# One step of a convolution, attention, pooling and feed-forward hybrid model

A Trainium2 kernel in Tile, and a series of changes to it. Each change is traced through the code, then its result is given.

The kernel runs a 512-token prompt and 8 × 8 sample tokens through a convolution module, cross-attention, pooling and feed-forward stages, with matrix products built from fp16 high and low halves. One large SBUF tile is cut by hand into fixed regions (`G0`, `T0`, `HT0`, `X0`) and 2048-word weight slots handed out by `slot()` and returned by `release()`. In `conv_module`, `pair(p)` fills channel group `p` of `PE_`, and the jobs in `PLAN` convolve it on VectorE or on ScalarE with GpSimd into `CT`. `prefix_s` and `fresh_s` build the sample part in `CTs`, then `ln_a` and `ln_b` normalise and feed the output projection. No waits are written by hand: overlapping reads and writes, taken in code order, become dependencies and semaphore waits.

## The inputs

The reference program's inputs, by name, type and shape:

~~~text
x_prompt: float32 [1, 512, 1024]
x_sample: float32 [8, 8, 1024]
mem_prompt: float32 [1, 256, 1024]
state_conv: float32 [1, 8, 30, 1024]
state_pool: float32 [1, 8, 15, 1024]
state_ffn: float32 [2, 8, 2, 5632]
cache_mem_k: float32 [2, 8, 256, 4, 256]
cache_mem_v: float32 [2, 8, 256, 4, 256]
norm_gains: float32 [2, 7, 1024]
a_w_in: float32 [1, 1024, 2048]
a_b_in: float32 [1, 2048]
a_w_dw: float32 [1, 31, 1024]
a_b_dw: float32 [1, 1024]
a_ln_g: float32 [1, 1024]
a_ln_b: float32 [1, 1024]
a_w_out: float32 [1, 1024, 1024]
a_b_out: float32 [1, 1024]
p_w_group: float32 [1, 4, 256, 256]
p_scale: float32 [1, 1024]
c_w_q: float32 [2, 1024, 1024]
c_w_kv: float32 [2, 1024, 2048]
c_w_o: float32 [2, 1024, 1024]
f_w_up: float32 [2, 1024, 5632]
f_w_dw: float32 [2, 3, 5632]
f_b_dw: float32 [2, 5632]
f_w_down: float32 [2, 2816, 1024]
~~~

## The kernel

This version passes the check below. Parts that the changes do not touch are left out, as marked.

~~~python
from collections import deque
from contextlib import ExitStack
import concourse.bass as bass
import concourse.tile as tile
from concourse import mybir
from concourse.masks import make_identity
F32 = mybir.dt.float32
F16 = mybir.dt.float16
AF = mybir.ActivationFunctionType
ALU = mybir.AluOpType
AX = mybir.AxisListType
D = 1024
SEQ = 512
NB = 8
NS = 8
TS = NB * NS
CW = 31
NMEM = 256
NH = 4
DFF = 2816
NFF = DFF // 128
POOLW = (2, 4, 8, 16)
PP = 15
RMS_EPS = 1e-6
LN_EPS = 1e-5
WS = 64.0
IWS = 1.0 / WS
GS = 8.0
PSC = 4096.0
EXT = 594
TAPN = 592
class Rot:
    def __init__(self, items):
        self.items, self.i = items, -1
    def __call__(self):
        self.i = (self.i + 1) % len(self.items)
        return self.items[self.i]
class Step:
    def __init__(self, tc, ctx, ins, outs):
        self.tc, self.nc, self.A, self.O = tc, tc.nc, ins, outs
        nw = 53200
        sb = ctx.enter_context(tc.tile_pool(name="sb", bufs=1))
        ps = ctx.enter_context(tc.tile_pool(name="ps", bufs=1, space=bass.MemoryType.PSUM))
        dr = ctx.enter_context(tc.tile_pool(name="dr", bufs=1, space=bass.MemoryType.DRAM))
        self.M = sb.tile([128, nw], F32, name="mem")
        self.P = ps.tile([128, 4096], F32, name="psum")
        self.KVD = dr.tile([2, 2, 2, 128, D], F32, name="kvd")
        off = 0
        def take(n):
            nonlocal off
            o, off = off, off + n
            return o
# ... lines 53 to 79 left out
    def f(self, off, n, P=128):
        return self.M[:P, off:off + n]
    def h(self, off, n16, P=128):
        return self.M[:P, off:off + n16 // 2].bitcast(F16)
    def bank(self, b, n=512, P=128):
        return self.P[:P, b * 512:b * 512 + n]
    def sc(self, n=1):
        i = self.small()
        if i + n > 88:
            self.small.i = n - 1
            i = 0
        else:
            self.small.i = i + n - 1
        return self.f(self.SM0 + i, n)
    def slot(self, key=None):
        if key and self.lent and key[0] in ("K", "V") and key[2] in self.lent_to:
            return self.lent.pop(0)
        if key and key[0] == "kv" and self.spare:
            return self.spare.popleft()
        assert self.free, "no slot"
        return self.free.popleft()
    def slot_off(self, s):
        if s >= 100:
            return s
        return self.R0 + 2048 * s
    def release(self, s):
        if s < 100:
            self.free.append(s)
        elif s in self.spares:
            self.spare.append(s)
    def mm(self, out, a, b, start, stop):
        self.nc.tensor.matmul(out, a, b, start=start, stop=stop)
    def tr(self, out, in_):
        P = in_.shape[0]
        self.nc.tensor.matmul(out, in_, self.ident[:P, :P], is_transpose=True, start=True, stop=True)
    def cp(self, out, in_, scale=1.0):
        self.nc.scalar.activation(out, in_, AF.Copy, scale=scale)
    def lo(self, out, src, hi, scale=1.0):
        self.nc.vector.scalar_tensor_tensor(out, src, scale, hi, op0=ALU.mult, op1=ALU.subtract)
    def build_units(self):
        A = self.A
        units = []
        def ws(name, w):
            v = w.rearrange("(k p) n -> p k n", p=128)
            def add(tag, c0):
                units.append(((name, tag), [v[:, 0:4, c0:c0 + 256], v[:, 4:8, c0:c0 + 256]], WS, None))
            return add
        def nat(name, w, nk):
            v = w.rearrange("(k p) n -> p k n", p=128)
            for j in range(nk // 2):
                units.append(((name, j), [v[:, 2 * j, :], v[:, 2 * j + 1, :]], WS, None))
        add = ws("in", A["a_w_in"][0])
        def kv(l, n):
            v = A["c_w_kv"][l].rearrange("(k p) n -> p k n", p=128)
            for g in range(2):
                units.append((("kv", l, n, g),
                              [v[:, 4 * g:4 * g + 2, n * 512:n * 512 + 512],
                               v[:, 4 * g + 2:4 * g + 4, n * 512:n * 512 + 512]], *((1.0, "R") if l == 0 else (WS, None))))
# ... lines 138 to 153 left out
            def smp(nm, src, b):
                v = src[l, b].rearrange("(t p) h d -> t p (h d)", p=128)
                units.append(((nm, l, b), [v[0], v[1]], 1.0, "T" if nm == "K" else None))
# ... lines 157 to 174 left out
    def emit_dma(self, upto):
        while self.n_dma < min(upto, 2 * len(self.units)):
            u, half = divmod(self.n_dma, 2)
            src = self.units[u][1][half]
            if self.units[u][3] == "R":
                if u not in self.direct:
                    return
                dst = self.f(self.direct[u] + half * 1024, 1024)
            else:
                self.rawat[self.n_dma] = self.rawq()
                dst = self.f(self.RAW0 + self.rawat[self.n_dma] * 1024, 1024)
            if len(src.shape) == 3:
                dst = dst.rearrange("p (a b) -> p a b", a=src.shape[1])
            elif len(src.shape) == 4:
                dst = dst.rearrange("p (a b c) -> p a b c", a=src.shape[1], b=src.shape[2])
            self.nc.sync.dma_start(dst, src)
            self.n_dma += 1
    def convert_next(self, off):
# ... lines 193 to 204 left out
        for half in range(2):
            n = 2 * self.n_cv + half
            self.emit_dma(n + 1)
            raw = self.f(self.RAW0 + self.rawat[n] * 1024, 1024)
            if kind is None:
                hi = self.h(off + half * 512, 1024)
                lo = self.h(off + 1024 + half * 512, 1024)
                self.cp(hi, raw, scale)
                if key[0] == "V" and (key[2], half) in self.VPOOL:
                    self.nc.gpsimd.tensor_tensor(lo, raw, hi, op=ALU.subtract)
                else:
                    self.lo(lo, raw, hi, scale)
            else:
                v = self.h(off, 4096).rearrange("p (s c m) -> p s c m", s=2, c=8)
                self.split_T(raw, 128, *[v[:, i, :, half * 128:half * 128 + 128] for i in range(2)])
            self.emit_dma(n + 1 + self.ahead(n))
        self.n_cv += 1
        return key
    def ahead(self, n):
        m = n + 1 + self.NRAW
        for u in range((n + 1) // 2, min(m // 2 + 1, len(self.units))):
            key = self.units[u][0]
            if key[0] in ("K", "V") and key[2] == "P" and not self.kv_done[key[1]]:
                return max(0, 2 * u - (n + 1))
        return self.NRAW
    def pump(self, n=1):
        while n > 0 and self.n_cv < len(self.units):
            key = self.units[self.n_cv][0]
            if not self.free and not (key[0] == "kv" and self.spare) and not (self.lent and key[0] in ("K", "V") and key[2] in self.lent_to):
                return
            s = self.slot(key)
            self.have[self.convert_next(self.slot_off(s))] = s
            n -= 1
    def get(self, key):
        while key not in self.have:
            s = self.slot(self.units[self.n_cv][0])
            self.have[self.convert_next(self.slot_off(s))] = s
        return self.slot_off(self.have[key])
    def drop(self, key):
        self.release(self.have.pop(key))
    def gain(self, ap, o=None):
        if o is None:
            o = self.GAIN0 + self.gq() * D
        g = self.f(o, D)
        self.nc.sync.dma_start(g, ap.partition_broadcast(128))
        return g
    def rstd(self, ms, P, eps):
        a, r = self.sc(), self.sc()
        self.nc.gpsimd.tensor_scalar(a[:P], ms, 1.0, eps, op0=ALU.mult, op1=ALU.add)
        self.nc.gpsimd.tensor_tensor(r[:P], a[:P], self.mhalf[:P], op=ALU.pow)
        return r[:P]
    def post_norm(self, src, t, P, scale, g, tmp, add=None):
        x = self.f(self.X0 + t * D, D, P)
        tmp = tmp[:P]
        ms = self.sc()[:P]
        self.nc.scalar.activation(tmp, src, AF.Square, scale=1.0 / 32, accum_out=ms)
        r = self.rstd(ms, P, RMS_EPS * scale * scale)
        self.nc.vector.scalar_tensor_tensor(tmp, src, r, g[:P], op0=ALU.mult, op1=ALU.mult)
        (add or self.nc.vector).tensor_tensor(x, x, tmp, op=ALU.add)
    def pre_norm(self, x, P, g, h0):
        h0 = h0[:P]
        ms = self.sc()[:P]
        self.nc.scalar.activation(h0, x, AF.Square, scale=1.0 / 32, accum_out=ms)
        r = self.rstd(ms, P, RMS_EPS)
        self.nc.vector.scalar_tensor_tensor(h0, x, r, g[:P], op0=ALU.mult, op1=ALU.mult)
    def split_T(self, h0, P, hi, lo):
        for q in range(2):
            t = self.bank(self.trb()).rearrange("p (c m) -> p c m", c=4)
            for j in range(4):
                c = q * 4 + j
                self.tr(t[:, j, :P], h0[:P, c * 128:(c + 1) * 128])
            hh = hi[:, q * 4:q * 4 + 4]
            self.cp(hh, t[:, :, :P])
            self.nc.vector.tensor_tensor(lo[:, q * 4:q * 4 + 4], t[:, :, :P], hh, op=ALU.subtract)
    def split_D(self, src, o, dst):
        hi, lo = self.h(o, 1024), self.h(o + 512, 1024)
        self.cp(hi, src)
        self.nc.vector.tensor_tensor(lo, src, hi, op=ALU.subtract)
        self.nc.sync.dma_start_transpose(out=dst[0], in_=hi)
        self.nc.sync.dma_start_transpose(out=dst[1], in_=lo)
    def HT(self):
        return self.h(self.HT0, 8192).rearrange("p (c s m) -> p c s m", c=8, s=2)
    def HTs(self):
        return self.h(self.HT0 + 4096, 1024).rearrange("p (c s m) -> p c s m", c=8, s=2)
    def ht_views(self, t):
        if t < 4:
            v = self.HT()[:, :, :, t * 128:(t + 1) * 128]
        else:
            v = self.HTs()
        return v[:, :, 0, :], v[:, :, 1, :]
    def ws_prompt(self, out, off, c0, m0=0, m1=512):
        hi = self.h(off, 2048).rearrange("p (k n) -> p k n", k=8)
        lo = self.h(off + 1024, 2048).rearrange("p (k n) -> p k n", k=8)
        H = self.HT()
        o = out[:, m0:m1]
        for k in range(8):
            self.mm(o, hi[:, k, c0:c0 + 128], H[:, k, 0, m0:m1], k == 0, False)
            self.mm(o, hi[:, k, c0:c0 + 128], H[:, k, 1, m0:m1], False, False)
            self.mm(o, lo[:, k, c0:c0 + 128], H[:, k, 0, m0:m1], False, k == 7)
    def ws_sample(self, out, off, c0):
        hi = self.h(off, 2048).rearrange("p (k n) -> p k n", k=8)
        lo = self.h(off + 1024, 2048).rearrange("p (k n) -> p k n", k=8)
        H = self.HTs()
        for k in range(8):
            self.mm(out, hi[:, k, c0:c0 + 128], H[:, k, 0], k == 0, False)
            self.mm(out, hi[:, k, c0:c0 + 128], H[:, k, 1], False, False)
            self.mm(out, lo[:, k, c0:c0 + 128], H[:, k, 0], False, k == 7)
    def ws_both(self, outp, outs, off, c0):
        hi = self.h(off, 2048).rearrange("p (k n) -> p k n", k=8)
        lo = self.h(off + 1024, 2048).rearrange("p (k n) -> p k n", k=8)
        H, S = self.HT(), self.HTs()
# ... lines 316 to 324 left out
    def nat_w(self, off, kk):
        return (self.h(off + kk * 512, 1024), self.h(off + 1024 + kk * 512, 1024))
    def nat_prompt(self, acc, act, woff, nk, hook=None):
        for k in range(nk):
            if k == nk - 1 and hook:
# ... lines 330 to 338 left out
            for n in range(2):
                self.mm(acc[:, n * 512:n * 512 + 512], a, wh[:, n * 512:n * 512 + 512], False, en)
    def nat_last(self, acc, act, woff, nk, half):
        for n in range(2):
            c = slice(n * 512, n * 512 + 512)
# ... lines 344 to 349 left out
            half(n)
    def nat_sample(self, acc, act, woff, nk, order=None, hooks=None):
        order = order or list(range(nk))
        for i, k in enumerate(order):
# ... lines 354 to 362 left out
    def fold(self, acc, tmp, out):
        self.cp(tmp[:64], acc[64:128])
        self.nc.vector.tensor_tensor(out[:64], acc[:64], tmp[:64], op=ALU.add)
    def natural_stage(self, act_p, act_s, woff, nk, chain, fin, tmps, pre=None, post=None,
                      order=None, hooks=None):
        hook = None
        for t in range(4):
            if pre:
                pre(t)
            acc = self.bank(self.acc(), 1024)
            self.nat_prompt(acc, lambda k, s: act_p(t, k, s), woff, nk, hook)
            chain(t, 128, acc)
            hook = (lambda t=t: fin(t))
            if post:
                post(t)
        if pre:
            pre(4)
        acc = self.bank(self.acc(), 1024)
        if hooks:
            hooks = {i: (lambda n=n: hook() if n == "fin3" else n()) for i, n in hooks.items()}
        self.nat_sample(acc, act_s, woff, nk, order, hooks)
        self.fold(acc, tmps[0], tmps[1])
        return hook, (lambda: chain(4, 64, tmps[1][:64])), (lambda: fin(4))
    def q_fin(self, h0, bufs):
        def fin(t):
            hi, lo = self.ht_views(t)
            if t < self.NFD:
                self.split_D(h0, bufs(), (hi, lo))
            else:
                self.split_T(h0, 128 if t < 4 else TS, hi, lo)
        return fin
    def start(self):
# ... lines 395 to 398 left out
        def later(*a):
            todo.append(a)
        st = self.slot()
        so = self.slot_off(st)
        r0 = 0
        for nm, n in (("a_b_in", 16), ("a_b_dw", 8), ("a_ln_g", 8), ("a_ln_b", 8)):
# ... lines 405 to 422 left out
            later(self.f(o, 128)[:44], A["f_b_dw"][l].rearrange("(c p) -> c p", p=128))
            blocks2.append((o, 44))
        def load_x(t):
            nc.sync.dma_start(self.f(self.X0 + t * D, D), A["x_prompt"][0, t * 128:(t + 1) * 128, :])
        for o in self.SORD:
            if o == "g":
                g0 = self.gain(A["norm_gains"][0, 0])
            elif o == "w":
                self.emit_dma(self.n_dma + 1)
            elif o == "C":
                self.cst = self.slot()
                cso = self.slot_off(self.cst)
                for i in range(2):
                    nc.sync.dma_start(self.f(cso + i * D, D)[:120],
                                      A["state_conv"][0, i * 4:i * 4 + 4].rearrange("b r d -> (b r) d"))
            elif o == "4":
                nc.sync.dma_start(self.f(self.X0 + 4 * D, D, TS), A["x_sample"].rearrange("b s d -> (b s) d"))
            else:
                load_x(int(o))
        for a in todo:
            nc.sync.dma_start(*a)
        self.ident = self.f(self.ID0, 128)
        make_identity(nc, self.ident)
        self.mhalf = self.f(self.SM0 + 88, 1)
        nc.gpsimd.memset(self.mhalf, -0.5)
        self.psc = self.f(self.SM0 + 89, 1)
        nc.gpsimd.memset(self.psc, PSC)
        self.b_in = lambda c: self.f(self.PA0 + c, 1)
        self.b_dw = lambda c: self.f(self.PA0 + 16 + c, 1)
        self.ln_g = lambda c: self.f(self.PA0 + 24 + c, 1)
        self.ln_b = lambda c: self.f(self.PA0 + 32 + c, 1)
        self.w_dw = lambda k, c: self.f(self.PA0 + 40 + k * 8 + c, 1)
        self.w_dw4 = lambda k, c: self.f(self.PA0 + 40 + k * 8 + c, 4)
        self.b_dw4 = lambda c: self.f(self.PA0 + 16 + c, 4)
        h0 = [self.f(self.T0 + i * D, D) for i in range(4)]
        h0.append(self.f(self.ST0, D))
        self.trb = Rot([4, 5, 6, 7])
        def fin(t):
            hi, lo = self.ht_views(t)
            self.split_T(h0[t], 128 if t < 4 else TS, hi, lo)
        for t in range(5):
            P = 128 if t < 4 else TS
            self.pre_norm(self.f(self.X0 + t * D, D, P), P, g0, h0[t])
            fin(t)
        for bl, dst, n in ((blocks, self.PA0, 304), (blocks2, self.PF0, 352)):
            tb = self.bank(self.trb())
            c = 0
            for o, m in bl:
                self.tr(tb[:, c:c + m], self.f(o, 128)[:m])
                c += m
            self.cp(self.f(dst, n), tb[:, :n])
        self.release(st)
    def fw(self, l, k, c):
        return self.f(self.PF0 + l * 176 + k * 44 + c, 1)
    def fb(self, l, c):
        return self.f(self.PF0 + l * 176 + 132 + c, 1)
    def mem_load(self):
        self.ms = self.slot()
        mo = self.slot_off(self.ms)
        for t in range(2):
            self.nc.sync.dma_start(self.f(mo + t * D, D), self.A["mem_prompt"][0, t * 128:(t + 1) * 128, :])
    def mem_turn(self):
# ... lines 485 to 499 left out
        for q in range(4):
# ... lines 501 to 505 left out
            for j in range(2):
# ... lines 507 to 510 left out
                nc.vector.scalar_tensor_tensor(v1[:, c, 1], tb[:, j], g, v1[:, c, 0], op0=ALU.mult,
                                               op1=ALU.subtract)
        self.release(self.ms)
    def mem_r(self, l, t):
        return self.f(self.SM0 + 90 + 2 * l + t, 1)
    def kv_part(self, l, n):
        nc = self.nc
        s, v = self.mts[l]
        o = self.f(self.slot_off(self.kvs) + (n % 2) * 1024, 1024).rearrange("p (t n) -> p t n", t=2)
        for t in range(2):
            acc = self.bank(self.kvb())
            ts = slice(t * 128, t * 128 + 128)
            for k in range(8):
# ... lines 524 to 531 left out
                self.mm(acc, v[:, k, 1, ts], wh, False, k == 7)
            self.cp(o[:, t], acc, self.mem_r(l, t))
        self.drop(("kv", l, n, 0))
        self.drop(("kv", l, n, 1))
        dst = self.O[5 + n // 2][l, 0].rearrange("(t p) h d -> p t (h d)", p=128)
        nc.sync.dma_start(dst[:, :, n % 2 * 512:n % 2 * 512 + 512], o)
        kd = self.KVD[l, n // 2].rearrange("t p n -> p t n")
        nc.sync.dma_start(kd[:, :, n % 2 * 512:n % 2 * 512 + 512], o)
        if n == 3:
            self.kv_done[l] = True
            self.release(s)
            if l == 1:
                self.release(self.kvs)
    LATE = 100
    ASEQ = "P0 S0 P1 S1 S2 T0 P2 S3 T1 S4 P3 V0 S5 T2 S6 S7"
    QP = ((0, 0, 0, 2, 1, 1, 1, 1, 2, 1, 1, 1, 2), (2, 1, 1, 1, 1, 0, 0, 0, 2, 1, 1, 1, 2))
    ES = (1,)
    SORD = "0gw1w23C4w"
    PB = 2
    QG = ()
    HK = (8, 14, 20)
    KG = ((1, 0), (1, 1), (2, 0), (2, 1), (3, 0), (3, 1))
    KGC = 6
    BLK = ((0, 512),)
    SMA = ()
    SMP = ()
    XA = ()
    XO = ()
    VPOOL = ()
    NFD = 4
    LT = (0, 1)
    SPV = ((0, 1), (2, 3, 4, 5), (6, 7), ())
    VP = 2
    GATE = ()
    TD = ""
    SP = (0,) * 8
    CP = (1,) * 5
    KV_TAIL = 4
    POOL_PROD = ()
    LATE_S = 20
    DK = 4
    S_ACT = 2
    FRESH_DVE = False
    PLAN = {0: (("d", 0),), 1: (("p", 1),), 2: (("d", 2),), 3: (("p", 3),), 4: (("d", 4),), 5: (("p", 5),),
            6: (("d", 6),), 7: (("d", 7),)}
    def conv_module(self, l):
        nc, A = self.nc, self.A
        PE_ = self.f(self.G0, 8 * 606).rearrange("p (c n) -> p c n", c=8)
        SE_ = self.f(self.G0 + 4848, 8 * 304).rearrange("p (c b n) -> p c b n", c=8, b=8)
        CT = self.f(self.G0 + 8576, 4096).rearrange("p (c n) -> p c n", c=8)
        CTs = self.f(self.G0 + 8064, 512).rearrange("p (c n) -> p c n", c=8)
        CMP = PE_[:, :, 542:606]
        nc.gpsimd.memset(PE_[:, :, 0:30], 0.0)
        self.mts = {}
        self.kvb = Rot([0, 1, 2, 3])
        self.trb = Rot([6])
        pbanks = Rot([self.bank(5), self.bank(7)])
        pslot = self.slot()
        po = self.slot_off(pslot)
        prods = Rot([self.f(po + i * 512, 512) for i in range(4)]
                    + [self.f(self.T0 + 3328, 512), self.f(self.T0 + 3840, 512)])
        sprod_at = (self.ST0, self.ST0 + 512, self.T0 + 2304, self.T0 + 2816)
        n0s = [self.f(o, D) for o in (self.G0 + 4848, self.G0 + 5872, po, po + D, self.G0 + 4848)]
        sprods = Rot([self.f(o, 512) for o in sprod_at])
        def conv_dve(cs):
            bk = [pbanks() for _ in cs]
            for b, c in zip(bk, cs):
                nc.vector.tensor_scalar(b, PE_[:, c, 0:512], self.w_dw(0, c), self.b_dw(c), op0=ALU.mult, op1=ALU.add)
            for k in range(1, CW):
                for b, c in zip(bk, cs):
                    o = b if k < CW - 1 else CT[:, c]
                    nc.vector.scalar_tensor_tensor(o, PE_[:, c, k:k + 512], self.w_dw(k, c), b,
                                                   op0=ALU.mult, op1=ALU.add)
        def conv_pool(c):
            if c in self.POOL_PROD:
                nc.gpsimd.tensor_scalar(CT[:, c], PE_[:, c, 0:512], self.w_dw(0, c), self.b_dw(c),
                                        op0=ALU.mult, op1=ALU.add)
            else:
                nc.scalar.activation(CT[:, c], PE_[:, c, 0:512], AF.Identity, scale=self.w_dw(0, c), bias=self.b_dw(c))
            for k in range(1, CW):
                pr = prods()
                if c in self.POOL_PROD:
                    nc.gpsimd.tensor_scalar(pr, PE_[:, c, k:k + 512], self.w_dw(k, c), 1.0, op0=ALU.mult, op1=ALU.mult)
                else:
                    self.cp(pr, PE_[:, c, k:k + 512], self.w_dw(k, c))
                nc.gpsimd.tensor_tensor(CT[:, c], CT[:, c], pr, op=ALU.add)
        sv = CTs.rearrange("p c (b s) -> p c b s", b=8)
        def w8(k, n):
            return self.f(self.PA0 + 40 + k * 8, 8).unsqueeze(2).unsqueeze(3).to_broadcast([128, 8, 8, n])
        def prefix_s(ks):
            for k in ks:
                n = min(8, 30 - k)
                pr = sprods().rearrange("p (c b s) -> p c b s", c=8, b=8)[:, :, :, :n]
                a = self.S_ACT
                nc.vector.tensor_tensor(pr[:, a:], SE_[:, a:, :, k:k + n], w8(k, n)[:, a:], op=ALU.mult)
                for c in range(a):
                    self.cp(pr[:, c], SE_[:, c, :, k:k + n], self.w_dw(k, c))
                if k == 0:
                    b = self.f(self.PA0 + 16, 8).unsqueeze(2).unsqueeze(3).to_broadcast([128, 8, 8, 8])
                    nc.gpsimd.tensor_tensor(sv, pr, b, op=ALU.add)
                else:
                    nc.gpsimd.tensor_tensor(sv[:, :, :, :n], sv[:, :, :, :n], pr, op=ALU.add)
        def fresh_s():
            new = CMP.rearrange("p c (b s) -> p c b s", b=8)
            for k in range(CW - 8, CW):
                n = 30 - k
                v = sprods().rearrange("p (c b s) -> p c b s", c=8, b=8)[:, :, :, n:]
                nc.vector.tensor_tensor(v, new[:, :, :, :8 - n], w8(k, 8 - n), op=ALU.mult)
                nc.vector.tensor_tensor(sv[:, :, :, n:], sv[:, :, :, n:], v, op=ALU.add)
        KIND = {"d": lambda *c: conv_dve(c), "p": conv_pool}
        def pair(p):
            j, c0 = p // 2, (p % 2) * 128
            acc = self.bank(2 * (p % self.PB), 1024)
            sm = self.bank(4)[:, (p % 2) * 128:(p % 2) * 128 + 128]
            og = self.get(("in", ("g", j)))
            if p == 0:
                for m0, m1 in self.BLK:
                    self.ws_prompt(acc[:, 512:1024], og, c0, m0, m1)
                self.ws_sample(sm[:, 64:128], og, c0)
            else:
                self.ws_both(acc[:, 512:1024], sm[:, 64:128], og, c0)
            oa = self.get(("in", ("a", j)))
            self.ws_both(acc[:, 0:512], sm[:, 0:64], oa, c0)
            if p % 2:
                self.drop(("in", ("a", j)))
                self.drop(("in", ("g", j)))
            ua = self.f(self.T0 + (p % 2) * 1152, 576)
            sg = self.f(self.T0 + (p % 2) * 1152 + 576, 576)
            nc.scalar.activation(sg[:, 0:512], acc[:, 512:1024], AF.Sigmoid, scale=IWS, bias=self.b_in(8 + p))
            nc.scalar.activation(ua[:, 0:512], acc[:, 0:512], AF.Identity, scale=IWS, bias=self.b_in(p))
            nc.scalar.activation(sg[:, 512:576], sm[:, 64:128], AF.Sigmoid, scale=IWS, bias=self.b_in(8 + p))
            nc.scalar.activation(ua[:, 512:576], sm[:, 0:64], AF.Identity, scale=IWS, bias=self.b_in(p))
            nc.vector.tensor_tensor(PE_[:, p, 30:606], ua, sg, op=ALU.mult)
            with self.tc.high_priority(offset=-self.LATE if p < 7 else 0):
                for job in self.PLAN.get(p, ()):
                    KIND[job[0]](*job[1:])
        def state_turn():
            so = self.slot_off(self.cst)
            for i in range(2):
                for q in range(2):
                    t = self.bank(self.trb()).rearrange("p (c m) -> p c m", c=4)
                    for j in range(4):
                        c = q * 4 + j
                        self.tr(t[:, j, :120], self.f(so + i * D + c * 128, 128)[:120])
                    self.cp(SE_[:, q * 4:q * 4 + 4, i * 4:i * 4 + 4, 0:30],
                            t[:, :, :120].rearrange("p c (b r) -> p c b r", b=4))
            self.release(self.cst)
        state_turn()
        pair(0)
        self.pump(2)
        with self.tc.high_priority(offset=-self.LATE_S):
            prefix_s(range(CW - 1))
        pair(1)
        self.pump(1)
        self.mem_load()
        for p in range(2, 8):
            pair(p)
            if p == 6:
                self.mem_turn()
            self.pump(1 if p < 7 else 2)
        self.spares = (self.HT0, self.HT0 + 2048)
        self.spare.extend(self.spares)
        self.pump(2)
        nslot = self.slot()
        no = self.slot_off(nslot)
        for i, n in ((0, 30), (1, 64)):
            o = self.f(no + i * D, D)
            for q in range(2):
                t = self.bank(self.trb())
                for j in range(4):
                    c = q * 4 + j
                    self.tr(t[:n, j * 128:(j + 1) * 128], PE_[:, c, 512:542] if i == 0 else CMP[:, c])
                self.cp(o[:n, q * 512:(q + 1) * 512], t[:n])
            if i == 0:
                nc.sync.dma_start(self.O[2][0, 0], o[:30])
            else:
                for b in range(NB):
                    nc.sync.dma_start(self.O[7][0, b, 22:30], o[b * 8:b * 8 + 8])
        nc.sync.dma_start(self.O[7][0, :, 0:22], A["state_conv"][0, :, 8:30])
        self.release(nslot)
        parts = deque((a, n) for a in range(2) for n in range(4))
        def kv_pump():
            while self.units[self.n_cv][0][0] == "kv" and (self.spare or self.free):
                self.pump(1)
        def kv_next():
            if parts:
                self.kv_part(*parts.popleft())
                kv_pump()
                for _ in range(2):
                    if self.units[self.n_cv][0][0] == "aout":
                        self.pump(1)
        for _ in range(8 - self.KV_TAIL):
            kv_next()
        self.smb, self.trb = Rot([4, 5]), Rot([6, 7])
        CS = self.h(self.G0, 8192).rearrange("p (c s m) -> p c s m", c=8, s=2)
        CSs = self.h(self.G0 + 4096, 1024).rearrange("p (c s m) -> p c s m", c=8, s=2)
        bb = self.f(self.G0 + 11648, D)
        s0 = self.f(self.T0, 2 * D)
        tmp, tmp2, h0 = self.f(self.T0 + 2 * D, D), self.f(self.T0 + 3 * D, D), self.f(self.ST0, D)
        def ln_a(t):
            P = 128 if t < 4 else TS
            n0 = n0s[t]
            acc = self.bank((4, 2)[t % 2], 1024)
            for c in range(8):
                self.tr(acc[:P, c * 128:(c + 1) * 128], CT[:, c, t * 128:(t + 1) * 128] if t < 4 else CTs[:, c])
            bs = self.sc(12)[:P]
            mv = self.sc(2)[:P]
            for q in range(2):
                nc.vector.bn_stats(bs[:, q * 6:q * 6 + 6], acc[:P, q * 512:q * 512 + 512])
            nc.vector.bn_aggr(mv, bs)
            r = self.rstd(mv[:, 1:2], P, LN_EPS)
            nmr = self.sc()[:P]
            nc.vector.scalar_tensor_tensor(nmr, mv[:, 0:1], -1.0, r, op0=ALU.mult, op1=ALU.mult)
            nc.scalar.activation(n0[:P], acc[:P], AF.Identity, scale=r, bias=nmr)
        def ln_b(ts):
            n = len(ts)
            P = 128 if ts[0] < 4 else TS
            v = s0.rearrange("p (c m) -> p c m", c=8)[:, :, :n * P]
            dst = CS[:, :, :, ts[0] * 128:ts[0] * 128 + n * 128] if ts[0] < 4 else CSs
            for q in range(4):
                tb = self.bank(self.trb()).rearrange("p (c m) -> p c m", c=2)
                for j in range(2):
                    c = q * 2 + j
                    for i, t in enumerate(ts):
                        self.tr(tb[:, j, i * P:i * P + P], n0s[t][:P, c * 128:(c + 1) * 128])
                    nc.scalar.activation(v[:, c], tb[:, j, :n * P], AF.Silu, scale=self.ln_g(c), bias=self.ln_b(c))
                cs = slice(q * 2, q * 2 + 2)
                self.cp(dst[:, cs, 0, :], v[:, cs], GS)
                self.lo(dst[:, cs, 1, :], v[:, cs], dst[:, cs, 0, :], GS)
        self.kvb = Rot([0, 1])
        for t in range(4):
            ln_a(t)
        fresh_s()
        kv_next()
        nc.sync.dma_start(bb, A["a_b_out"][0].partition_broadcast(128))
        gp = self.gain(A["norm_gains"][l, 1])
        gn = self.gain(A["norm_gains"][l, 2])
        ln_b((0, 1))
        kv_next()
        while parts:
            kv_next()
        assert len(self.spare) == 2
        self.spare.clear()
        self.spares = ()
        offs = {j: self.get(("aout", j)) for j in range(4)}
        def chain(t, P, src):
            nc.vector.scalar_tensor_tensor(tmp2[:P], bb[:P], WS * GS, src, op0=ALU.mult, op1=ALU.add)
            self.post_norm(tmp2[:P], t, P, WS * GS, gp, tmp, nc.gpsimd if t in self.XA else None)
            self.pre_norm(self.f(self.X0 + t * D, D, P), P, gn, h0)
        bufs = Rot([self.G0 + 8576 + i * D for i in range(3)])
        def pre(t):
            if t == 1:
                ln_b((2, 3))
                self.release(pslot)
            if t == 2:
                ln_a(4)
            if t == 3:
                ln_b((4,))
        for j in self.QG:
            self.after[(("q", 0), j)] = CSs[:, 7, 1, 63:64]
        pend = self.natural_stage(lambda t, k, s: CS[:, k, s, t * 128:(t + 1) * 128],
                                  lambda k: CSs[:, k].rearrange("p s m -> p (s m)"),
                                  lambda j: offs[j], 8, chain, self.q_fin(h0, bufs), (tmp, tmp2), pre)
        for j in range(4):
            self.drop(("aout", j))
        self.trb = Rot([6, 7])
        return pend
    def attention(self, l, pend):
        nc, A = self.nc, self.A
        fin3, chain4, fin4 = pend
        QT = self.h(self.G0, 8192).rearrange("p (c s m) -> p c s m", c=8, s=2)
        OT = self.h(self.G0 + 4096, 8192).rearrange("p (c s m) -> p c s m", c=8, s=2)
        QB = self.h(self.G0 + 8192, 8 * 1088)
        def q_eval_p(m, bk):
            hi = QT[:, m, 0]
            self.cp(hi, self.bank(bk), IWS)
            self.lo(QT[:, m, 1], self.bank(bk), hi, IWS)
        def q_eval_s(m, sm):
            v = QB[:, m * 1088:(m + 1) * 1088].rearrange("p (b n) -> p b n", n=136)
            src = sm[:, 0:64].rearrange("p (b s) -> p b s", b=8)
            self.cp(v[:, :, 0:8], src, IWS)
            self.lo(v[:, :, 64:72], src, v[:, :, 0:8], IWS)
        def q_off(m):
            return self.get((("q", l), m // 2)), (m % 2) * 128
        def q_s(m):
            sm = self.bank(self.smb())
            self.ws_sample(sm[:, 0:64], *q_off(m))
            q_eval_s(m, sm)
        QP = self.QP[l]
        for m in range(4):
            self.ws_prompt(self.bank(m), *q_off(m), 0, 384)
            if m == 0:
                fin3()
                chain4()
            self.pump(QP[m])
        fin4()
        for m in range(4):
            self.ws_prompt(self.bank(m), *q_off(m), 384, 512)
            q_eval_p(m, m)
            self.pump(QP[4 + m])
        self.ffn_state_load(l)
        for i in range(8):
            nc.gpsimd.memset(self.f(self.G0 + 8192 + i * 544, 544), 0.0)
        self.ffn_state_turn()
        for m in range(4, 8):
            self.ws_prompt(self.bank(m - 4), *q_off(m))
# ... lines 838 to 846 left out
        def k_views(off):
            return (self.h(off, 2048).rearrange("p (c m) -> p c m", c=8),
                    self.h(off + 1024, 2048).rearrange("p (c m) -> p c m", c=8))
        ss = self.bank(0, 1024)
        abk = Rot([2])
        self.trb = Rot([6, 7, 4, 5])
        pbuf = [self.f(self.T0, D), self.f(self.T0 + D, D)]
        PT = self.h(self.T0 + 2 * D, 4096).rearrange("p (c s m) -> p c s m", c=8, s=2)
        def softmax(s, p, P, t):
            mx, nb, sm, rc = (self.sc(4)[:P] for _ in range(4))
            nc.vector.tensor_reduce(mx, s.rearrange("p (h m) -> p h m", h=NH), axis=AX.X, op=ALU.max)
            nc.vector.tensor_scalar(nb, mx, -1.0 / 16, None, op0=ALU.mult)
            for h in range(NH):
                nc.scalar.activation(p[:, h * 256:(h + 1) * 256], s[:, h * 256:(h + 1) * 256], AF.Exp,
                                     scale=1.0 / 16, bias=nb[:, h:h + 1], accum_out=sm[:, h:h + 1])
            nc.vector.reciprocal(rc, sm)
            for h in range(NH):
                ph = p[:, h * 256:(h + 1) * 256]
# ... lines 865 to 895 left out
        def p_T(t):
            p = pbuf[t % 2]
            r = slice((t % 2) * 128, (t % 2) * 128 + 128)
            if str(t) in self.TD:
                self.split_D(p, self.HT0 + t * D, [PT[:, :, s, r] for s in range(2)])
            else:
                self.split_T(p, 128, PT[:, :, 0, r], PT[:, :, 1, r])
# ... lines 903 to 980 left out
        def chain(t, P, src):
            self.post_norm(src, t, P, WS * GS, gp, tmp, nc.gpsimd if t in self.XO else None)
            self.pre_norm(self.f(self.X0 + t * D, D, P), P, gn, h0)
            self.pump(self.CP[t])
        def pre(t):
            if t == 1:
                if "V1" not in self.ASEQ:
                    pv(1)
                self.drop(("V", l, "P"))
                sample_pT()
                self.pump(self.VP)
                for b in self.SPV[0]:
                    sample_pv(b)
                    self.pump(1)
                self.lent = []
            elif t > 1:
                for b in self.SPV[t - 1]:
                    sample_pv(b)
                    self.pump(1)
# ... lines 1000 to 1007 left out
    def ffn_state_load(self, l):
        nc, A = self.nc, self.A
        self.fst = self.slot()
        so = self.slot_off(self.fst)
        v = A["state_ffn"][l].rearrange("b r (c k) -> c (b r) k", k=128)
        for g in range(6):
            n = min(8, 44 - g * 8)
            nc.sync.dma_start(self.f(so + g * 128, 128)[:n * 16], v[g * 8:g * 8 + n])
# ... lines 1016 to 1026 left out
    def Gp(self):
        return self.h(self.G0, 4 * 22 * 256).rearrange("p (t k s m) -> p t k s m", t=4, k=NFF, s=2)
    def Gs(self):
        return self.h(self.G0 + 4 * 2816, NFF * 128).rearrange("p (k s m) -> p k s m", k=NFF, s=2)
    def ffn(self, l, pend):
# ... lines 1032 to 1040 left out
        def evac_p(p, acc):
            e = ext[p % 2]
            self.cp(e[:, :, 2:514], acc.rearrange("p (g n) -> p g n", g=2), IWS)
        def process(p, sm):
            e, c = ext[p % 2], cb[p % 2]
            es = e[:, :, 514:594].rearrange("p g (b s) -> p g b s", s=10)
# ... lines 1047 to 1095 left out
        def u_off(p, g):
            return self.get((("up", l), (("g", "v")[g], p // 2))), (p % 2) * 128
        def u_drop(p):
            if p % 2:
                for g in "gv":
                    self.drop((("up", l), (g, p // 2)))
        accs = [self.bank(self.acc(), 1024) for _ in range(2)]
        def u_p(p, g, m0=0, m1=512):
            self.ws_prompt(accs[p % 2][:, g * 512:(g + 1) * 512], *u_off(p, g), m0, m1)
        def u_s(p):
            sm = self.bank(self.smb())
            for g in range(2):
                self.ws_sample(sm[:, g * 64:(g + 1) * 64], *u_off(p, g))
            return sm
# ... lines 1110 to 1171 left out
        def fin(t):
            if l == 0:
                self.pool_T(t, (h0, h1)[t % 2], (h1, h0)[t % 2])
# ... lines 1175 to 1180 left out
        if l == 1:
# ... lines 1182 to 1192 left out
            ms = self.sc(2)
            def half(n):
                c = slice(n * 512, n * 512 + 512)
                nc.scalar.activation(h0[:, c], acc[:, c], AF.Square, scale=1.0 / 32, accum_out=ms[:, n:n + 1])
# ... lines 1197 to 1215 left out
    def pool_band(self, o):
# ... lines 1217 to 1219 left out
        BS = self.f(o + 1024, 60).rearrange("p (w n) -> p w n", w=4)
        BP = self.f(o + 1084, 256).rearrange("p (w n) -> p w n", w=4)
        BN = self.f(o + 1340, 256).rearrange("p (w n) -> p w n", w=4)
        self.band = (B0, B1, BS, BP, BN)
        def keep(ap, pattern, base, cm):
            nc.gpsimd.affine_select(out=ap, in_=ap, pattern=pattern, compare_op=ALU.is_ge, fill=0.0,
                                    base=base, channel_multiplier=cm)
# ... lines 1227 to 1249 left out
    def pt_views(self, t):
        o = self.G0 + t * 2816
        if t < 4:
            v = self.h(o, 2048).rearrange("p (c s m) -> p c s m", c=8, s=2)
        else:
            v = self.h(o, 1024).rearrange("p (c s m) -> p c s m", c=8, s=2)
        return v
    def pool_T(self, t, h0, hprev):
        nc = self.nc
        B0, B1, BS, BP, BN = self.band
        P = 128 if t < 4 else TS
# ... lines 1261 to 1295 left out
        def wlo(g):
            return wl0[:, g] if g < 3 else wl1
# ... lines 1298 to 1336 left out
        def turn(t):
            hi, lo = self.ht_views(t)
            self.split_T(self.f(seg(t, 0), D), 128 if t < 4 else TS, hi, lo)
        self.pool_product, self.pool_turn = product, turn
        def post(t):
            if t == 1:
                weights()
            elif t == 2:
                product(0)
                product(1)
            elif t == 3:
                product(2)
        return post
    def pool_module(self, l, pend):
        fin3, chain4, fin4 = pend
        self.pool_product(3)
        chain4()
        def rest():
            fin4()
            self.pool_product(4)
        return (lambda: self.pool_turn(3)), rest, (lambda: self.pool_turn(4))
# ... lines 1358 to 1366 left out
def hybrid_step(tc, ins, outs):
    with ExitStack() as ctx:
        if True:
            Step(tc, ctx, ins, outs).body()
_INS = ['x_prompt', 'x_sample', 'mem_prompt', 'state_conv', 'state_pool', 'state_ffn', 'cache_mem_k', 'cache_mem_v',
        'norm_gains', 'a_w_in', 'a_b_in', 'a_w_dw', 'a_b_dw', 'a_ln_g', 'a_ln_b', 'a_w_out', 'a_b_out',
        'p_w_group', 'p_scale', 'c_w_q', 'c_w_kv', 'c_w_o', 'f_w_up', 'f_w_dw', 'f_b_dw', 'f_w_down']
_OUTS = [((1, 512, 1024), 'float32'), ((8, 8, 1024), 'float32'), ((1, 1, 30, 1024), 'float32'),
# ... lines 1375 to 1377 left out
def kernel(**inputs):
# ... lines 1379 to 1385 left out
    for name in _INS:
        a = _np.ascontiguousarray(inputs[name])
        arrays[f"in_{name}_dram"] = a
        ins[name] = nc.dram_tensor(f"in_{name}_dram", a.shape, _mybir.dt.from_np(a.dtype), kind="ExternalInput").ap()
    for i, (shape, dtype) in enumerate(_OUTS):
        dt = _mybir.dt.from_np(_np.dtype(dtype))
        outs.append(nc.dram_tensor(f"out_{i}_dram", shape, dt, kind="ExternalOutput").ap())
# ... lines 1393 to 1397 left out
~~~

## The check

Each version is built for the chip and then run in the instruction-level simulator with its race detector on. The run must end, and the outputs must be finite and agree with the reference within bounds. A version can fail by a data race (a PSUM bank conflict among them), a semaphore race, a deadlock, NaN or inf, wrong values, a read of memory that it has not written, or a refusal by the build. The simulator fills memory that was never written with NaN and refuses most reads of bytes that still belong to an earlier tile. Tile gives a tile its slot at its first write; tiles of one tag take their slots in the order in which the code first writes them, while other ready work may be reordered; a deadlock over slots is found when the kernel is built.

## Change 1, to the kernel above

~~~diff
--- before.py
+++ after.py
@@ -780,13 +780,17 @@
             self.pre_norm(self.f(self.X0 + t * D, D, P), P, gn, h0)
         bufs = Rot([self.G0 + 8576 + i * D for i in range(3)])
         def pre(t):
+            if t == 0:
+                ln_a(2)
+                ln_a(3)
+                nc.sync.dma_start(bb, A["a_b_out"][0].partition_broadcast(128))
             if t == 1:
                 ln_b((2, 3))
-                self.release(pslot)
             if t == 2:
                 ln_a(4)
             if t == 3:
                 ln_b((4,))
+                self.release(pslot)
         for j in self.QG:
             self.after[(("q", 0), j)] = CSs[:, 7, 1, 63:64]
         pend = self.natural_stage(lambda t, k, s: CS[:, k, s, t * 128:(t + 1) * 128],
~~~

The change makes `pre(0)` run `ln_a(2)` and `ln_a(3)` and load `bb` again, and moves `self.release(pslot)` from `pre(1)` to `pre(3)`. Two things are to be checked: whether all channels of `CT` still hold the convolution output when `pre(0)` reads them, and whether every `slot()` call made while `pslot` is held longer finds a free slot.

`CT` starts at `self.G0 + 8576` with 512 words per channel. `bb = self.f(self.G0 + 11648, D)` begins (11648 − 8576) / 512 = 6 channels in, so its 1024 words are channels 6 and 7. The code runs `ln_a(t)` for four tiles, `fresh_s()`, `kv_next()`, then loads `bb`. `pre(0)` comes later, inside `natural_stage`. Its `ln_a(2)` transposes `CT[:, c, 256:384]` for all eight `c`, and channels 6 and 7 now hold the output bias. `bn_stats` spans the whole row, so mean and variance go wrong for every column. The result overwrites the good rows in `n0s[2]`, and `ln_a(3)` does the same to `n0s[3]`.

For the slots, the four `aout` keys are fetched before `natural_stage`. From `pre(1)` to `pre(3)`, `chain`, `fin`, `ln_a` and `ln_b` work at fixed offsets and call no `slot()`, so the longer hold starves nothing.

`ln_b((2, 3))` then builds `CS` for prompt rows 256 to 511 from the spoiled `n0s`. Tiles 0 and 1 were normalised before the load, and tile 4 reads `CTs`. Rows 256 to 511 come out finite but wrong.

Verdict: it gives wrong values.

Result: the version gave wrong values.

~~~text
output 0 (1, 512, 1024): relative error 3.033e-01 (under 2e-2 is asked for); farthest at (0, 352, 27): 4.204116344451904 for -1.1695665121078491
output 1 (8, 8, 1024): relative error 2.210e-06 (under 2e-2 is asked for); farthest at (5, 4, 907): -4.199270725250244 for -4.199239253997803
output 2 (1, 1, 30, 1024): relative error 5.581e-07 (under 2e-2 is asked for); farthest at (0, 0, 18, 227): -2.235133409500122 for -2.2351365089416504
output 3 (1, 1, 15, 1024): relative error 3.851e-01 (under 2e-2 is asked for); farthest at (0, 0, 5, 742): -1.5270928144454956 for 0.11912523955106735
output 4 (2, 1, 2, 5632): relative error 3.886e-01 (under 2e-2 is asked for); farthest at (1, 0, 1, 1288): 0.1501549333333969 for -1.6946964263916016
[cut]
~~~

## Change 2, to the kernel above

This one passes the check and is taken as given; some later changes start from it.

~~~diff
--- before.py
+++ after.py
@@ -216,7 +216,7 @@
                     self.lo(lo, raw, hi, scale)
             else:
                 v = self.h(off, 4096).rearrange("p (s c m) -> p s c m", s=2, c=8)
-                self.split_T(raw, 128, *[v[:, i, :, half * 128:half * 128 + 128] for i in range(2)])
+                self.split_D(raw, self.turn_buf(), [v[:, i, :, half * 128:half * 128 + 128] for i in range(2)])
             self.emit_dma(n + 1 + self.ahead(n))
         self.n_cv += 1
         return key
@@ -570,7 +570,7 @@
     POOL_PROD = ()
     LATE_S = 20
     DK = 4
-    S_ACT = 2
+    S_ACT = 4
     FRESH_DVE = False
     PLAN = {0: (("d", 0),), 1: (("p", 1),), 2: (("d", 2),), 3: (("p", 3),), 4: (("d", 4),), 5: (("p", 5),),
             6: (("d", 6),), 7: (("d", 7),)}
@@ -800,6 +800,7 @@
         nc, A = self.nc, self.A
         fin3, chain4, fin4 = pend
         QT = self.h(self.G0, 8192).rearrange("p (c s m) -> p c s m", c=8, s=2)
+        self.turn_buf = Rot([self.G0 + 4096 + i * D for i in range(4)])
         OT = self.h(self.G0 + 4096, 8192).rearrange("p (c s m) -> p c s m", c=8, s=2)
         QB = self.h(self.G0 + 8192, 8 * 1088)
         def q_eval_p(m, bk):
@@ -818,6 +819,10 @@
             self.ws_sample(sm[:, 0:64], *q_off(m))
             q_eval_s(m, sm)
         QP = self.QP[l]
+        early = None
+        if l in self.ES:
+            early = self.slot()
+            late, self.turn_buf = self.turn_buf, Rot([self.slot_off(early) + i * D for i in range(2)])
         for m in range(4):
             self.ws_prompt(self.bank(m), *q_off(m), 0, 384)
             if m == 0:
@@ -825,6 +830,12 @@
                 chain4()
             self.pump(QP[m])
         fin4()
+        if early is not None:
+            self.release(early)
+            self.turn_buf = late
+        if l in self.GATE:
+            for i in range(4):
+                nc.gpsimd.tensor_copy(self.h(self.turn_buf(), 2)[:, 0:1], self.HTs()[:, 7, 1, 63:64])
         for m in range(4):
             self.ws_prompt(self.bank(m), *q_off(m), 384, 512)
             q_eval_p(m, m)
~~~

## Change 3, on top of change 2

~~~diff
--- before.py
+++ after.py
@@ -429,18 +429,17 @@
                 g0 = self.gain(A["norm_gains"][0, 0])
             elif o == "w":
                 self.emit_dma(self.n_dma + 1)
-            elif o == "C":
-                self.cst = self.slot()
-                cso = self.slot_off(self.cst)
-                for i in range(2):
-                    nc.sync.dma_start(self.f(cso + i * D, D)[:120],
-                                      A["state_conv"][0, i * 4:i * 4 + 4].rearrange("b r d -> (b r) d"))
             elif o == "4":
                 nc.sync.dma_start(self.f(self.X0 + 4 * D, D, TS), A["x_sample"].rearrange("b s d -> (b s) d"))
             else:
                 load_x(int(o))
         for a in todo:
             nc.sync.dma_start(*a)
+        self.cst = self.slot()
+        cso = self.slot_off(self.cst)
+        for i in range(2):
+            nc.sync.dma_start(self.f(cso + i * D, D)[:120],
+                              A["state_conv"][0, i * 4:i * 4 + 4].rearrange("b r d -> (b r) d"))
         self.ident = self.f(self.ID0, 128)
         make_identity(nc, self.ident)
         self.mhalf = self.f(self.SM0 + 88, 1)
@@ -546,7 +545,7 @@
     ASEQ = "P0 S0 P1 S1 S2 T0 P2 S3 T1 S4 P3 V0 S5 T2 S6 S7"
     QP = ((0, 0, 0, 2, 1, 1, 1, 1, 2, 1, 1, 1, 2), (2, 1, 1, 1, 1, 0, 0, 0, 2, 1, 1, 1, 2))
     ES = (1,)
-    SORD = "0gw1w23C4w"
+    SORD = "0gw1w234w"
     PB = 2
     QG = ()
     HK = (8, 14, 20)
@@ -573,7 +572,7 @@
     S_ACT = 4
     FRESH_DVE = False
     PLAN = {0: (("d", 0),), 1: (("p", 1),), 2: (("d", 2),), 3: (("p", 3),), 4: (("d", 4),), 5: (("p", 5),),
-            6: (("d", 6),), 7: (("d", 7),)}
+            6: (("d", 6),), 7: (("d", 7), ("x",), ("s",))}
     def conv_module(self, l):
         nc, A = self.nc, self.A
         PE_ = self.f(self.G0, 8 * 606).rearrange("p (c n) -> p c n", c=8)
@@ -590,8 +589,7 @@
         po = self.slot_off(pslot)
         prods = Rot([self.f(po + i * 512, 512) for i in range(4)]
                     + [self.f(self.T0 + 3328, 512), self.f(self.T0 + 3840, 512)])
-        sprod_at = (self.ST0, self.ST0 + 512, self.T0 + 2304, self.T0 + 2816)
-        n0s = [self.f(o, D) for o in (self.G0 + 4848, self.G0 + 5872, po, po + D, self.G0 + 4848)]
+        sprod_at = (self.G0 + 7280, self.T0 + 4096)
         sprods = Rot([self.f(o, 512) for o in sprod_at])
         def conv_dve(cs):
             bk = [pbanks() for _ in cs]
@@ -619,6 +617,8 @@
         def w8(k, n):
             return self.f(self.PA0 + 40 + k * 8, 8).unsqueeze(2).unsqueeze(3).to_broadcast([128, 8, 8, n])
         def prefix_s(ks):
+            for o in sprod_at:
+                nc.gpsimd.tensor_copy(self.f(o, 1), CT[:, 7, 511:512])
             for k in ks:
                 n = min(8, 30 - k)
                 pr = sprods().rearrange("p (c b s) -> p c b s", c=8, b=8)[:, :, :, :n]
@@ -632,13 +632,13 @@
                 else:
                     nc.gpsimd.tensor_tensor(sv[:, :, :, :n], sv[:, :, :, :n], pr, op=ALU.add)
         def fresh_s():
-            new = CMP.rearrange("p c (b s) -> p c b s", b=8)
+            e = nc.vector if self.FRESH_DVE else nc.gpsimd
             for k in range(CW - 8, CW):
                 n = 30 - k
-                v = sprods().rearrange("p (c b s) -> p c b s", c=8, b=8)[:, :, :, n:]
-                nc.vector.tensor_tensor(v, new[:, :, :, :8 - n], w8(k, 8 - n), op=ALU.mult)
-                nc.vector.tensor_tensor(sv[:, :, :, n:], sv[:, :, :, n:], v, op=ALU.add)
-        KIND = {"d": lambda *c: conv_dve(c), "p": conv_pool}
+                pr = sprods().rearrange("p (c b s) -> p c b s", c=8, b=8)[:, :, :, n:]
+                e.tensor_tensor(pr, SE_[:, :, :, 30:30 + 8 - n], w8(k, 8 - n), op=ALU.mult)
+                e.tensor_tensor(sv[:, :, :, n:], sv[:, :, :, n:], pr, op=ALU.add)
+        KIND = {"d": lambda *c: conv_dve(c), "p": conv_pool, "s": fresh_s, "x": lambda: prefix_s(range(CW - 1))}
         def pair(p):
             j, c0 = p // 2, (p % 2) * 128
             acc = self.bank(2 * (p % self.PB), 1024)
@@ -725,13 +725,14 @@
         self.smb, self.trb = Rot([4, 5]), Rot([6, 7])
         CS = self.h(self.G0, 8192).rearrange("p (c s m) -> p c s m", c=8, s=2)
         CSs = self.h(self.G0 + 4096, 1024).rearrange("p (c s m) -> p c s m", c=8, s=2)
+        n0s = [self.f(po + i * D, D) for i in range(2)]
         bb = self.f(self.G0 + 11648, D)
         s0 = self.f(self.T0, 2 * D)
         tmp, tmp2, h0 = self.f(self.T0 + 2 * D, D), self.f(self.T0 + 3 * D, D), self.f(self.ST0, D)
         def ln_a(t):
             P = 128 if t < 4 else TS
-            n0 = n0s[t]
-            acc = self.bank((4, 2)[t % 2], 1024)
+            n0 = n0s[t % 2]
+            acc = self.bank(4, 1024)
             for c in range(8):
                 self.tr(acc[:P, c * 128:(c + 1) * 128], CT[:, c, t * 128:(t + 1) * 128] if t < 4 else CTs[:, c])
             bs = self.sc(12)[:P]
@@ -753,17 +754,14 @@
                 for j in range(2):
                     c = q * 2 + j
                     for i, t in enumerate(ts):
-                        self.tr(tb[:, j, i * P:i * P + P], n0s[t][:P, c * 128:(c + 1) * 128])
+                        self.tr(tb[:, j, i * P:i * P + P], n0s[t % 2][:P, c * 128:(c + 1) * 128])
                     nc.scalar.activation(v[:, c], tb[:, j, :n * P], AF.Silu, scale=self.ln_g(c), bias=self.ln_b(c))
                 cs = slice(q * 2, q * 2 + 2)
                 self.cp(dst[:, cs, 0, :], v[:, cs], GS)
                 self.lo(dst[:, cs, 1, :], v[:, cs], dst[:, cs, 0, :], GS)
-        self.kvb = Rot([0, 1])
-        for t in range(4):
-            ln_a(t)
-        fresh_s()
+        ln_a(0)
+        ln_a(1)
         kv_next()
-        nc.sync.dma_start(bb, A["a_b_out"][0].partition_broadcast(128))
         gp = self.gain(A["norm_gains"][l, 1])
         gn = self.gain(A["norm_gains"][l, 2])
         ln_b((0, 1))
@@ -780,13 +778,17 @@
             self.pre_norm(self.f(self.X0 + t * D, D, P), P, gn, h0)
         bufs = Rot([self.G0 + 8576 + i * D for i in range(3)])
         def pre(t):
+            if t == 0:
+                ln_a(2)
+                ln_a(3)
+                nc.sync.dma_start(bb, A["a_b_out"][0].partition_broadcast(128))
             if t == 1:
                 ln_b((2, 3))
-                self.release(pslot)
             if t == 2:
                 ln_a(4)
             if t == 3:
                 ln_b((4,))
+                self.release(pslot)
         for j in self.QG:
             self.after[(("q", 0), j)] = CSs[:, 7, 1, 63:64]
         pend = self.natural_stage(lambda t, k, s: CS[:, k, s, t * 128:(t + 1) * 128],
~~~

The change loads `state_conv` after `todo`, adds `prefix_s` and `fresh_s` to `PLAN[7]`, has `fresh_s` read `SE_`, and reworks the `sprods`, `n0s` and `ln_a` order. Two things are to be checked: whether `SE_[:, :, :, 30:38]` holds the new sample columns when `fresh_s` reads it, and whether `CT[:, 7, 511:512]` has been written at every call of `prefix_s`.

`SE_` has 38 columns per batch. `state_turn` writes `0:30`, and `pair` writes its product to `PE_[:, p, 30:606]`. `SE_` is a view local to `conv_module`, and no line there writes columns 30 to 37. `fresh_s` multiplies `SE_[:, :, :, 30:30 + 8 - n]`, first column 30, finally all eight. That is a read of unwritten memory, and on a chip it would add stale values into `CTs`.

`prefix_s` now has two calls: the new job `("x",)` in `PLAN[7]`, and the kept call `prefix_s(range(CW - 1))` after `pair(0)`. Each begins with `nc.gpsimd.tensor_copy(self.f(o, 1), CT[:, 7, 511:512])`. `CT[:, 7]` is written by `conv_dve` at `k` = 30 in `pair(7)`, while `PLAN[0]` writes only `CT[:, 0]`. The early call therefore reads an unwritten word.

This read is met first. The write of `CT[:, 7]` must wait for it, the later marker copy waits for that write, and `fresh_s` reuses buffers behind the later `prefix_s`. On a chip the marker word alone would be harmless, since products 0 and 1 overwrite both buffers. The simulator refuses the read.

Verdict: it reads memory that it has not written, or goes out of bounds.

Result: the version read memory that it had not written, or went out of bounds.

~~~text
RuntimeError: Attempt to read data for sbuf tensor mem_63 (id: 6) accessed memory that's uninitialized
~~~

## Change 4, on top of change 2

This one passes the check and is taken as given; later changes start from it.

~~~diff
--- before.py
+++ after.py
@@ -441,6 +441,11 @@
                 load_x(int(o))
         for a in todo:
             nc.sync.dma_start(*a)
+        self.cst = self.slot()
+        cso = self.slot_off(self.cst)
+        for i in range(2):
+            nc.sync.dma_start(self.f(cso + i * D, D)[:120],
+                              A["state_conv"][0, i * 4:i * 4 + 4].rearrange("b r d -> (b r) d"))
         self.ident = self.f(self.ID0, 128)
         make_identity(nc, self.ident)
         self.mhalf = self.f(self.SM0 + 88, 1)
@@ -546,7 +551,7 @@
     ASEQ = "P0 S0 P1 S1 S2 T0 P2 S3 T1 S4 P3 V0 S5 T2 S6 S7"
     QP = ((0, 0, 0, 2, 1, 1, 1, 1, 2, 1, 1, 1, 2), (2, 1, 1, 1, 1, 0, 0, 0, 2, 1, 1, 1, 2))
     ES = (1,)
-    SORD = "0gw1w23C4w"
+    SORD = "0gw1w234w"
     PB = 2
     QG = ()
     HK = (8, 14, 20)
~~~

## Change 5, on top of change 4

~~~diff
--- before.py
+++ after.py
@@ -429,12 +429,6 @@
                 g0 = self.gain(A["norm_gains"][0, 0])
             elif o == "w":
                 self.emit_dma(self.n_dma + 1)
-            elif o == "C":
-                self.cst = self.slot()
-                cso = self.slot_off(self.cst)
-                for i in range(2):
-                    nc.sync.dma_start(self.f(cso + i * D, D)[:120],
-                                      A["state_conv"][0, i * 4:i * 4 + 4].rearrange("b r d -> (b r) d"))
             elif o == "4":
                 nc.sync.dma_start(self.f(self.X0 + 4 * D, D, TS), A["x_sample"].rearrange("b s d -> (b s) d"))
             else:
@@ -578,7 +572,7 @@
     S_ACT = 4
     FRESH_DVE = False
     PLAN = {0: (("d", 0),), 1: (("p", 1),), 2: (("d", 2),), 3: (("p", 3),), 4: (("d", 4),), 5: (("p", 5),),
-            6: (("d", 6),), 7: (("d", 7),)}
+            6: (("d", 6),), 7: (("d", 7), ("x",), ("s",))}
     def conv_module(self, l):
         nc, A = self.nc, self.A
         PE_ = self.f(self.G0, 8 * 606).rearrange("p (c n) -> p c n", c=8)
@@ -596,7 +590,6 @@
         prods = Rot([self.f(po + i * 512, 512) for i in range(4)]
                     + [self.f(self.T0 + 3328, 512), self.f(self.T0 + 3840, 512)])
         sprod_at = (self.ST0, self.ST0 + 512, self.T0 + 2304, self.T0 + 2816)
-        n0s = [self.f(o, D) for o in (self.G0 + 4848, self.G0 + 5872, po, po + D, self.G0 + 4848)]
         sprods = Rot([self.f(o, 512) for o in sprod_at])
         def conv_dve(cs):
             bk = [pbanks() for _ in cs]
@@ -624,6 +617,8 @@
         def w8(k, n):
             return self.f(self.PA0 + 40 + k * 8, 8).unsqueeze(2).unsqueeze(3).to_broadcast([128, 8, 8, n])
         def prefix_s(ks):
+            for o in sprod_at:
+                nc.gpsimd.tensor_copy(self.f(o, 1), CT[:, 7, 511:512])
             for k in ks:
                 n = min(8, 30 - k)
                 pr = sprods().rearrange("p (c b s) -> p c b s", c=8, b=8)[:, :, :, :n]
@@ -637,13 +632,13 @@
                 else:
                     nc.gpsimd.tensor_tensor(sv[:, :, :, :n], sv[:, :, :, :n], pr, op=ALU.add)
         def fresh_s():
-            new = CMP.rearrange("p c (b s) -> p c b s", b=8)
+            e = nc.vector if self.FRESH_DVE else nc.gpsimd
             for k in range(CW - 8, CW):
                 n = 30 - k
-                v = sprods().rearrange("p (c b s) -> p c b s", c=8, b=8)[:, :, :, n:]
-                nc.vector.tensor_tensor(v, new[:, :, :, :8 - n], w8(k, 8 - n), op=ALU.mult)
-                nc.vector.tensor_tensor(sv[:, :, :, n:], sv[:, :, :, n:], v, op=ALU.add)
-        KIND = {"d": lambda *c: conv_dve(c), "p": conv_pool}
+                pr = sprods().rearrange("p (c b s) -> p c b s", c=8, b=8)[:, :, :, n:]
+                e.tensor_tensor(pr, SE_[:, :, :, 30:30 + 8 - n], w8(k, 8 - n), op=ALU.mult)
+                e.tensor_tensor(sv[:, :, :, n:], sv[:, :, :, n:], pr, op=ALU.add)
+        KIND = {"d": lambda *c: conv_dve(c), "p": conv_pool, "s": fresh_s, "x": lambda: prefix_s(range(CW - 1))}
         def pair(p):
             j, c0 = p // 2, (p % 2) * 128
             acc = self.bank(2 * (p % self.PB), 1024)
@@ -667,6 +662,7 @@
             nc.scalar.activation(sg[:, 512:576], sm[:, 64:128], AF.Sigmoid, scale=IWS, bias=self.b_in(8 + p))
             nc.scalar.activation(ua[:, 512:576], sm[:, 0:64], AF.Identity, scale=IWS, bias=self.b_in(p))
             nc.vector.tensor_tensor(PE_[:, p, 30:606], ua, sg, op=ALU.mult)
+            self.cp(SE_[:, p, :, 30:38], CMP[:, p].rearrange("p (b s) -> p b s", b=8))
             with self.tc.high_priority(offset=-self.LATE if p < 7 else 0):
                 for job in self.PLAN.get(p, ()):
                     KIND[job[0]](*job[1:])
@@ -681,11 +677,9 @@
                     self.cp(SE_[:, q * 4:q * 4 + 4, i * 4:i * 4 + 4, 0:30],
                             t[:, :, :120].rearrange("p c (b r) -> p c b r", b=4))
             self.release(self.cst)
-        state_turn()
         pair(0)
         self.pump(2)
-        with self.tc.high_priority(offset=-self.LATE_S):
-            prefix_s(range(CW - 1))
+        state_turn()
         pair(1)
         self.pump(1)
         self.mem_load()
@@ -727,16 +721,18 @@
                         self.pump(1)
         for _ in range(8 - self.KV_TAIL):
             kv_next()
+        self.release(pslot)
         self.smb, self.trb = Rot([4, 5]), Rot([6, 7])
         CS = self.h(self.G0, 8192).rearrange("p (c s m) -> p c s m", c=8, s=2)
         CSs = self.h(self.G0 + 4096, 1024).rearrange("p (c s m) -> p c s m", c=8, s=2)
-        bb = self.f(self.G0 + 11648, D)
+        n0s = [self.f(self.G0 + 4608 + i * D, D) for i in range(2)]
+        bb = self.f(self.G0 + 6656, D)
         s0 = self.f(self.T0, 2 * D)
         tmp, tmp2, h0 = self.f(self.T0 + 2 * D, D), self.f(self.T0 + 3 * D, D), self.f(self.ST0, D)
         def ln_a(t):
             P = 128 if t < 4 else TS
-            n0 = n0s[t]
-            acc = self.bank((4, 2)[t % 2], 1024)
+            n0 = n0s[t % 2]
+            acc = self.bank(4, 1024)
             for c in range(8):
                 self.tr(acc[:P, c * 128:(c + 1) * 128], CT[:, c, t * 128:(t + 1) * 128] if t < 4 else CTs[:, c])
             bs = self.sc(12)[:P]
@@ -758,15 +754,13 @@
                 for j in range(2):
                     c = q * 2 + j
                     for i, t in enumerate(ts):
-                        self.tr(tb[:, j, i * P:i * P + P], n0s[t][:P, c * 128:(c + 1) * 128])
+                        self.tr(tb[:, j, i * P:i * P + P], n0s[t % 2][:P, c * 128:(c + 1) * 128])
                     nc.scalar.activation(v[:, c], tb[:, j, :n * P], AF.Silu, scale=self.ln_g(c), bias=self.ln_b(c))
                 cs = slice(q * 2, q * 2 + 2)
                 self.cp(dst[:, cs, 0, :], v[:, cs], GS)
                 self.lo(dst[:, cs, 1, :], v[:, cs], dst[:, cs, 0, :], GS)
-        self.kvb = Rot([0, 1])
-        for t in range(4):
-            ln_a(t)
-        fresh_s()
+        ln_a(0)
+        ln_a(1)
         kv_next()
         nc.sync.dma_start(bb, A["a_b_out"][0].partition_broadcast(128))
         gp = self.gain(A["norm_gains"][l, 1])
@@ -783,11 +777,13 @@
             nc.vector.scalar_tensor_tensor(tmp2[:P], bb[:P], WS * GS, src, op0=ALU.mult, op1=ALU.add)
             self.post_norm(tmp2[:P], t, P, WS * GS, gp, tmp, nc.gpsimd if t in self.XA else None)
             self.pre_norm(self.f(self.X0 + t * D, D, P), P, gn, h0)
-        bufs = Rot([self.G0 + 8576 + i * D for i in range(3)])
+        bufs = Rot([self.G0 + 8704 + i * D for i in range(3)])
         def pre(t):
+            if t == 0:
+                ln_a(2)
+                ln_a(3)
             if t == 1:
                 ln_b((2, 3))
-                self.release(pslot)
             if t == 2:
                 ln_a(4)
             if t == 3:
~~~

The change runs `prefix_s` and `fresh_s` from `PLAN[7]`, copies new columns into `SE_`, delays `state_turn`, releases `pslot` earlier, and moves `n0s`, `bb` and `bufs` to new offsets in `G0`. Two things are to be checked: whether `PE_` and `SE_` are fully read before `n0s` and `bb` overwrite them, and whether every `slot()` call finds a slot with `cst` held through `pair(0)`.

`PE_` spans `G0` to `G0 + 4848`, and `SE_` runs on to `G0 + 7280`. The new `n0s` covers `G0 + 4608` to `G0 + 6656`, and `bb` ends at `G0 + 7680`, short of `CTs` at `G0 + 8064`. `PE_` is read by the convolution jobs, by the new `self.cp` into `SE_`, and by the `nslot` transposes. `SE_` is read by `prefix_s` and `fresh_s` from `PLAN[7]`, after all eight pairs have filled columns 30 to 37. Every one of these stands before `ln_a(0)` in the code. The overlapping bytes make the `n0` activation and the `bb` load wait for them. `ln_a(2)` and `ln_a(3)` now read `CT` in `pre(0)`, before `fin(0)`, the hook of tile 1, first writes `bufs`.

During `pair(0)`, `pslot`, `cst` and the keys `("g", 0)` and `("a", 0)` hold four slots. The version it starts from holds five free-list slots when `offs` gathers four `aout` keys beside `pslot`, so four fit. `pump` returns when nothing is free. Before `mem_load`, `state_turn` returns one slot and `pair(1)` drops two, against one for `self.pump(1)`. Releasing `pslot` sooner only adds a slot, and `n0s` no longer lives there.

Verdict: it passes the check.

Result: the version passed the check.
